# A change to a kernel

A Trainium2 kernel in Tile. Each change is traced through the code before it is run; then its result is given, and at the end why.

## The inputs

From the reference program:

~~~python
D_MODEL = 1024
BATCH = 1
SEQ = 512
DEPTH = 2
HEAD_DIM = 64
N_MEM_HEADS = 4
MEM_WIDTH = N_MEM_HEADS * HEAD_DIM
SEQ_WIDTH = D_MODEL - MEM_WIDTH
N_MEM = 256
ROPE_THETA = 10000.0
DSA_HEADS = SEQ_WIDTH // HEAD_DIM
IDX_HEADS = 8
IDX_DIM = 64
DSA_MAX_TOPK = 256
SPARSE_Q_BLOCK = 32
GLA_HEADS = 4
GLA_DV = SEQ_WIDTH // GLA_HEADS
GLA_DK = GLA_DV // 2
GLA_GATE_RANK = 16
GLA_TAU = 16.0
GLA_CHUNK = 64
N_GROUPS = 4
EXPERTS_PER_GROUP = 8
EXPERT_TOPK = 2
EXPERT_FF = 256
ALPHA = (2 * DEPTH) ** 0.25
BETA = (8 * DEPTH) ** -0.25
LN_EPS = 1e-5
RMS_EPS = 1e-6
N_DSA_LAYERS = (DEPTH + 1) // 2
N_GLA_LAYERS = DEPTH // 2
DSA_SPLITS = [SEQ_WIDTH, SEQ_WIDTH, SEQ_WIDTH, IDX_HEADS * IDX_DIM, IDX_DIM, IDX_HEADS, MEM_WIDTH]
GLA_SPLITS = [GLA_HEADS * GLA_DK, GLA_HEADS * GLA_DK, SEQ_WIDTH, SEQ_WIDTH, GLA_GATE_RANK, MEM_WIDTH]
DSA_IN_WIDTH = sum(DSA_SPLITS)
GLA_IN_WIDTH = sum(GLA_SPLITS)
kernel_name = "hybrid_dsa_gla_memory_hmoe_deepnorm"
~~~

The reference program's inputs, by name, type and shape:

~~~text
x: float32 [1, 512, 1024]
mem: float32 [1, 256, 1024]
positions: int32 [1, 512]
dsa_w_in: float32 [1, 1024, 3144]
dsa_idx_k_g: float32 [1, 64]
dsa_idx_k_b: float32 [1, 64]
gla_w_in: float32 [1, 1024, 2576]
gla_w_gate: float32 [1, 16, 384]
gla_b_gate: float32 [1, 384]
gla_norm_g: float32 [1, 192]
w_mem_kv: float32 [2, 1024, 512]
w_out: float32 [2, 1024, 1024]
ln1_g: float32 [2, 1024]
ln1_b: float32 [2, 1024]
ln2_g: float32 [2, 1024]
ln2_b: float32 [2, 1024]
moe_w_group: float32 [2, 1024, 4]
moe_b_group: float32 [2, 4]
moe_w_router: float32 [2, 4, 1024, 8]
moe_b_router: float32 [2, 4, 8]
moe_w13: float32 [2, 4, 8, 1024, 512]
moe_w2: float32 [2, 4, 8, 256, 1024]
~~~

## The kernel

This version passes the check below. Parts that the changes do not touch are left out, as marked.

~~~python
import itertools
import math
from contextlib import ExitStack, contextmanager, nullcontext
import numpy as np
import concourse.bass as bass
import concourse.tile as tile
from concourse import mybir
from concourse._compat import with_exitstack
F32 = mybir.dt.float32
F32R = mybir.dt.float32r
BF16 = mybir.dt.bfloat16
I32 = mybir.dt.int32
# ... lines 13 to 15 left out
P = 128
S = 512
NT = S // P
D = 1024
KD = D // P
HD = 64
# ... lines 22 to 24 left out
NMEM = 256
MEM_H = 4
GH, GDK, GDV, GR = 4, 96, 192, 16
GATE_TAU = 16.0
NE = 32
FF = 256
CAP = 64
QE = 4
NBLK = S // CAP - 1
MAXBLK = 16
# ... lines 35 to 43 stand in the diff
SP = ()
CORD = 1
CPIN = 0
FILL = 1
FPIN = 0
# ... lines 49 to 62 left out
C_QI, C_KI, C_WI, C_QM = 2304, 2816, 2880, 2888
TWO_PI = 2.0 * math.pi
ARENA = 44 * 1024 + 128
CONST_COLS = {}
def _const_pack():
    cols, off = [], 0
    def add(name, a):
        nonlocal off
        a = np.asarray(a, np.float32).reshape(P, -1)
        CONST_COLS[name] = (off, a.shape[1])
        off += a.shape[1]
        cols.append(a)
    p = np.arange(P)
    add("ident", np.eye(P))
    add("before", p[:, None] < p[None, :])
    add("cum", (p[:, None] <= p[None, :]) / GATE_TAU)
    add("iota", np.broadcast_to(np.arange(1, S + 1), (P, S)))
    add("tok", np.arange(NT)[None, :] * P + p[:, None] + 1)
    add("rev", np.broadcast_to(NE - np.arange(NE), (P, NE)))
    add("blk", np.broadcast_to(1000 - np.arange(NE * NBLK), (P, NE * NBLK)))
    add("blk0", np.broadcast_to(np.arange(NE) * NBLK, (P, NE)))
    add("blk64", np.broadcast_to(np.arange(1, NBLK + 1) * CAP, (P, NBLK)))
    j = np.arange(0, HD, 2, dtype=np.float32)
    inv = (np.float32(10000.0) ** (-j / np.float32(HD))).astype(np.float32)
    add("inv", np.broadcast_to(inv, (P, HD // 2)))
    ii = np.arange(32)
    jj = p % 32
    masks = []
    for b in (16, 8, 4, 2, 1):
        m = (jj[:, None] // (2 * b) == ii[None, :] // (2 * b)) & (jj[:, None] % (2 * b) < b) & (ii[None, :] % (2 * b) >= b)
        masks.append(m)
    masks.append(jj[:, None] == ii[None, :])
    add("masks", np.stack(masks, 1))
    return np.concatenate(cols, 1)
CONSTS = _const_pack()
class Block:
    def __init__(self, arena, off, n):
        self.arena, self.off, self.n, self.aps = arena, off, n, {}
    def v(self, *shape, dt=F32, parts=P, at=0):
        n = math.prod(shape)
        if dt not in self.aps:
            self.aps[dt] = self.arena.place(self.off, self.n, dt)
        ap = self.aps[dt][:parts, at:at + n]
        if len(shape) > 1:
            names = "abcd"[:len(shape)]
            ap = ap.rearrange(f"p ({' '.join(names)}) -> p {' '.join(names)}",
                              **{c: k for c, k in zip(names[:-1], shape[:-1])})
        return ap
    def free(self):
        self.arena.put(self)
class Arena:
    UNIT = 32
    def __init__(self, nc, n):
        self.nc, self.count, self.now = nc, 0, 0
        self.base = -(-nc.sbuf_base // 32) * 32
        nc.alloc_sbuf_tensor("arena", [P, n + 8], F32)
        self.age = np.zeros(n // self.UNIT, np.int64)
        self.used = np.zeros(n // self.UNIT, bool)
    def place(self, off, n, dt):
        self.count += 1
# ... lines 123 to 141 stand in the diff
        return Block(self, i * self.UNIT, u * self.UNIT)
    def many(self, count, n, low=False):
        try:
            a = self.get(count * n, low)
        except MemoryError:
            if count == 1:
                raise
            return self.many(count // 2, n, low) + self.many(count - count // 2, n, low)
        return [Block(self, a.off + j * n, n) for j in range(count)]
    def parts(self, count, n, least):
        def some(n):
            try:
                return [self.get(n)]
# ... lines 155 to 158 left out
        used = self.used.copy()
        try:
            return [some(n) for _ in range(count)]
        except MemoryError:
            self.used = used
    def room(self):
        return int((~self.used).sum()) * self.UNIT
    def put(self, b):
        self.now += 1
        i, u = b.off // self.UNIT, b.n // self.UNIT
        assert self.used[i:i + u].all()
        self.used[i:i + u] = False
        self.age[i:i + u] = self.now
class Ring:
    def __init__(self, arena, n, count):
        self.blocks = arena.many(count, n)
    def next(self):
        self.blocks.append(self.blocks.pop(0))
        return self.blocks[-1]
    def free(self, n=None):
        for _ in range(n or len(self.blocks)):
            self.blocks.pop(0).free()
class Mix:
    SK = 6
    def __init__(self, arena):
        self.arena, self.tiles, self.cols = arena, None, {}
    def alloc(self):
        b = self.arena.many(2 * NT, self.SK * P, low=True)
        self.tiles = [b[2 * i:2 * i + 2] for i in range(NT)]
    def rows(self, k):
        if k < self.SK:
            if self.tiles is None:
                self.alloc()
            return [self.at(k, i) for i in range(NT)]
        if k not in self.cols:
            self.cols[k] = [self.arena.get(S, low=True) for _ in range(2)]
        return [tuple(b.v(S, dt=F32R) for b in self.cols[k])]
    def at(self, k, i):
        if k < self.SK:
            return tuple(self.tiles[i][j].v(P, dt=F32R, at=k * P) for j in range(2))
        return tuple(b.v(P, dt=F32R, at=i * P) for b in self.cols[k])
def run(steps, n=None):
    r = None
    for r in itertools.islice(steps, n):
        pass
    return r
class Trunk:
    def __init__(self, ctx, tc, ins, out, dbg=None, stop=None):
        self.ctx, self.tc, self.nc = ctx, tc, tc.nc
        self.ins, self.out, self.dbg, self.stop = ins, out, dbg or {}, stop
# ... lines 209 to 211 left out
    def pools(self):
        tc, ctx = self.tc, self.ctx
        e = ctx.enter_context
        self.const = e(tc.tile_pool(name="const", bufs=1))
        self.ar = Arena(self.nc, ARENA)
        self.pp = e(tc.tile_pool(name="pp", bufs=1))
        self.sm = e(tc.tile_pool(name="sm", bufs=3))
        self.ps = e(tc.tile_pool(name="ps", bufs=1, space=bass.MemoryType.PSUM))
        self.dram = e(tc.tile_pool(name="dram", bufs=1, space=bass.MemoryType.DRAM))
    @contextmanager
    def phase(self, name):
        with self.tc.tile_pool(name=name, bufs=2, reuse_waits="tile") as p:
            self.wk = p
            yield
    @contextmanager
    def in_order(self):
        bb = self.nc.cur_bb
        ins = bb.bb.instructions
        last = ins[-1]
        yield
        assert self.nc.cur_bb is bb
        start = next(k for k in reversed(range(len(ins))) if ins[k] is last) + 1
        prev = {}
        for i in ins[start:]:
# ... lines 236 to 239 left out
    def mm(self, shape, dt=F32):
        return self.ps.tile(shape, dt, name="mm", tag="mm", bufs=2)
    def sc(self, shape, dt=F32):
        return self.ps.tile(shape, dt, name="sc", tag="sc", bufs=2)
    def tr(self, shape, dt=F32):
        return self.ps.tile(shape, dt, name="tr", tag="tr", bufs=2)
    def pv(self, shape, dt=F32):
        return self.ps.tile(shape, dt, name="pv", tag="pv", bufs=2)
    def c(self, name):
        o, n = CONST_COLS[name]
        return self.cpack[:, o:o + n]
# ... lines 251 to 260 stand in the diff
    def split_pieces(self, view, n, kp=2):
        return [self.split_piece(view, n, q, kp) for q in range(KD // kp)]
    def piece(self, pieces, k, c0=0, c1=None):
        hi, lo, n, kp = pieces[k // pieces[0][3]]
        at = (k % kp) * n + c0
        w = (n if c1 is None else c1) - c0
        return hi.v(w, dt=F32R, at=at), lo.v(w, dt=F32R, at=at)
    def free_pieces(self, pieces):
        for hi, lo, _, _ in pieces:
            hi.free()
            lo.free()
    def mm3(self, ps, a, b):
        for k in range(KD):
            ah, al = a(k)
            bh, bl = b(k)
            self.nc.tensor.matmul(ps, ah, bh, start=(k == 0), stop=False)
            self.nc.tensor.matmul(ps, ah, bl, start=False, stop=False)
            self.nc.tensor.matmul(ps, al, bh, start=False, stop=(k == KD - 1))
# ... lines 279 to 285 stand in the diff
        self.before_b = self.const.tile([P, P], BF16, name="before_b")
        nc.vector.tensor_copy(self.before_b, self.c("before"))
        self.masks = self.const.tile([P, 6, 32], I32, name="masks")
        nc.vector.tensor_copy(self.masks.rearrange("p a b -> p (a b)"), self.c("masks"))
        self.eps = self.const.tile([P, 2], F32, name="eps")
        nc.gpsimd.memset(self.eps[:, 0:1], LN_EPS)
        nc.gpsimd.memset(self.eps[:, 1:2], RMS_EPS)
    def bcast_row(self, src, dst, eng=None):
        n = dst.shape[-1]
        ap = bass.AP(tensor=src.tensor, offset=src.offset, ap=[[0, P], [1, n]])
        return (eng or self.nc.scalar).dma_start(dst, ap)
    NORMS = ("ln1_g", "ln1_b", "ln2_g", "ln2_b")
    def load_norms(self, layer):
        self.rows = self.ar.get(D, low=True)
        for j, n in enumerate(self.NORMS):
            self.nc.sync.dma_start(self.rows.v(D)[32 * j:32 * j + 1], self.ins[n][layer][None, :])
    def spread_norm(self, name, dst):
        j = 32 * self.NORMS.index(name)
        self.nc.gpsimd.partition_broadcast(dst, self.rows.v(D)[j:j + 1])
    def rope_tables(self):
# ... lines 306 to 312 stand in the diff
        ang, nn, r, q = (tmp.v(n, at=j * n) for j in range(4))
        for i in range(NT):
            nc.vector.tensor_scalar(ang[:, i * 32:(i + 1) * 32], self.c("inv"), pf[:, i:i + 1], None, op0=OP.mult)
        nc.vector.tensor_scalar(nn, ang, 1.0 / TWO_PI, None, op0=OP.mult)
        big = 1.5 * 2.0 ** 23
        nc.vector.tensor_scalar(nn, nn, big, big, op0=OP.add, op1=OP.subtract)
        rest, parts = TWO_PI, []
        for _ in range(3):
            m, ex = math.frexp(rest)
            c = math.ldexp(math.floor(m * 256.0) / 256.0, ex)
            parts.append(c)
            rest -= c
        parts.append(rest)
        cur = ang
        for c in parts:
# ... lines 328 to 332 left out
        nc.vector.tensor_scalar(q, q, -1.0, math.pi / 2, op0=OP.mult, op1=OP.add)
        self.rope_b = self.ar.get(4 * n, low=True)
        self.ropeC = self.rope_b.v(NT, 2, 32)
        self.ropeS = self.rope_b.v(NT, 2, 32, at=2 * n)
# ... lines 337 to 342 left out
        tmp.free()
    def rope(self, src, nh, i):
        nc = self.nc
        if nh > 1:
            raw = self.wk.tile([P, nh * HD], F32, name="rope0", tag="rope0")
# ... lines 348 to 354 stand in the diff
        eng = nc.gpsimd if nh == 6 and self.half in RP else nc.vector
        eng.tensor_mul(t1.rearrange("p (h d) -> p h d", h=nh), src.rearrange("p (h d) -> p h d", h=nh), cb)
        for u in range(2):
            sb = self.ropeS[:, i, u, :][:, None, :].to_broadcast([P, nh, 32])
            nc.vector.tensor_mul(t24[:, :, u, :], s4[:, :, 1 - u, :], sb)
        nc.gpsimd.tensor_add(t1, t1, t2)
        return t1
    def transposes(self, srcs):
        t = self.tr([P, 4, P])
        for j, s in enumerate(srcs):
# ... lines 365 to 368 left out
    def mem_kv(self, layer):
        wv = self.ins["w_mem_kv"][layer].rearrange("(k p) c -> p k c", p=P)
        m = self.split_pieces(self.ins["memT"], NMEM, kp=4)
        kv = self.ar.get(4 * NMEM, low=True)
        kmT, vm = kv.v(2, NMEM), kv.v(2, NMEM, at=2 * NMEM)
        for half, dst in enumerate((kmT, vm)):
            w = self.split_pieces(wv[:, :, half * 256:(half + 1) * 256], 256)
            a, b = (m, w) if half else (w, m)
            for j in range(2):
                ps = self.mm([P, 512])
                self.mm3(ps[:, :NMEM], lambda k: self.piece(a, k, j * P, (j + 1) * P), lambda k: self.piece(b, k))
                self.copy_act(dst[:, j, :], ps[:, :NMEM])
                if j:
                    self.free_pieces(w)
                    if half:
                        self.free_pieces(m)
                yield kv, kmT, vm
    def softmax_rows(self, s_ap, n, bias, pr, pool=False):
# ... lines 387 to 390 left out
        if bias is not None:
            src = self.wk.tile([P, 512], F32, name="smask", tag="smask")
            nc.vector.tensor_tensor_reduce(out=src[:, :n], in0=s_ap, in1=bias, scale=1.0, scalar=-3.0e38,
# ... lines 394 to 399 left out
        nc.scalar.activation(pr, src, AF.Exp, bias=nm, scale=0.125, accum_out=sm)
# ... lines 401 to 406 left out
    def put_mixed(self, ps, mix, k):
        at = 0
        for h, l in mix.rows(k):
            n = h.shape[-1]
            self.copy_act(h, ps[:, at:at + n])
            self.nc.vector.tensor_sub(l, ps[:, at:at + n], h.bitcast(F32))
            at += n
    def attend_start(self):
        self.pr, self.pt = Ring(self.ar, 512, 3), Ring(self.ar, 512, 4)
    def attend_end(self):
        self.pr.free()
        self.pt.free()
    def attend(self, hp, q, k, vcol, nkeys, bias, mix, kmix):
        nc = self.nc
        o = self.pv([P, 512])
        for i in range(NT):
            nk = nkeys(i)
            pts = []
            for s in range(2):
# ... lines 426 to 428 left out
                self.softmax_rows(ps[:, :nk * P], nk * P, bias[i] if bias else None, pr[:, :nk * P],
                                  (s if bias else None) in SP)
# ... lines 431 to 433 left out
                pts.append(pt)
            for j in range(nk):
                for s in range(2):
                    nc.tensor.matmul(o[s * HD:(s + 1) * HD, i * P:(i + 1) * P], vcol(j, s), pts[s][:, j, :],
                                     start=(j == 0), stop=(j == nk - 1))
            if i == NT - 1:
                self.put_mixed(o, mix, kmix)
            yield
    def mem_attention(self, qmT, kmT, vm, mix):
        for j in range(2):
# ... lines 444 to 463 stand in the diff
            bh, bl = self.piece(w, k)
            for i, ps in enumerate(pss):
                ah, al = self.piece(x, k, i * P, (i + 1) * P)
                self.nc.tensor.matmul(ps[:, :n], ah, bh, start=(k == 0), stop=False)
                self.nc.tensor.matmul(ps[:, :n], ah, bl, start=False, stop=False)
# ... lines 469 to 471 left out
    def finish(self, lag=0):
        while len(self.later) > lag:
            f = self.later.pop(0)
            if f:
                f()
    def indexer(self, qiT, kiT, wi, bias, acc_b):
        nc = self.nc
        nc.gpsimd.memset(bias[0], 0.0)
        nc.gpsimd.affine_select(bias[0], bias[0], pattern=[[-1, P]], compare_op=OP.is_ge, fill=NEG, base=0,
                                channel_multiplier=1)
        for i in range(1, NT):
            n = (i + 1) * P
            acc = acc_b.v(n, at=(0, 0, 2, 5)[i] * P)
            for h in range(IDX_H):
                j, s = divmod(h, 2)
                ps = self.sc([P, 512])
                nc.tensor.matmul(ps[:, :n], qiT[s * HD:(s + 1) * HD, j, i * P:(i + 1) * P],
                                 kiT[s * HD:(s + 1) * HD, :n], start=True, stop=True)
                if h == 0:
                    nc.vector.tensor_scalar(acc, ps[:, :n], 0.0, wi[:, i, h:h + 1], op0=OP.max, op1=OP.mult)
                else:
                    t = self.wk.tile([P, 512], F32, name="sct", tag="smask")
# ... lines 494 to 505 left out
            nc.vector.tensor_scalar(bias[i], acc, TAKEN_T, NEG, op0=OP.is_ge, op1=OP.mult)
            self.dump(f"bias{i}", bias[i])
    def clear(self, Y, quarter):
        zb = self.ar.get(D)
        self.nc.gpsimd.memset(zb.v(D), 0.0)
        yv = Y.rearrange("(m p) f -> p m f", p=P)
        self.nc.scalar.dma_start(yv[:, 2 * quarter:2 * quarter + 2, :], zb.v(D)[:, None, :].to_broadcast([P, 2, D]))
        zb.free()
    def dsa_layer(self, Y):
        nc, tc, ar = self.nc, self.tc, self.ar
        wv = self.ins["dsa_w_in"][0].rearrange("(k p) c -> p k c", p=P)
# ... lines 517 to 534 stand in the diff
                r = self.rope(ps, 4, i)
                def fin():
                    t = self.transposes([r[:, j * P:(j + 1) * P] for j in range(2)])
# ... lines 538 to 544 stand in the diff
            nc.vector.bn_stats(st, ps[:, 0:HD])
            nc.vector.bn_aggr(mv, st)
            rstd = self.sm.tile([P, 1], F32, name="krs")
            nc.scalar.activation(rstd, mv[:, 1:2], AF.Sqrt, bias=self.eps[:, 0:1])
            nc.vector.reciprocal(rstd, rstd)
            kn = self.wk.tile([P, HD], F32, name="kn")
            nc.vector.tensor_scalar(kn, ps[:, 0:HD], mv[:, 0:1], rstd, op0=OP.subtract, op1=OP.mult)
            nc.vector.tensor_mul(kn, kn, kg)
            nc.vector.tensor_add(kn, kn, kb)
            r = self.rope(kn, 1, i)
            kd = kds.next().v(2, HD)
            nc.gpsimd.tensor_copy(kd[:, 0, :], r)
            nc.gpsimd.tensor_copy(kd[:, 1, :], r)
            nc.vector.tensor_scalar(wi[:, i, :], ps[:, HD:HD + IDX_H], (IDX_H ** -0.5) * (HD ** -0.5), None, op0=OP.mult)
            qm = qms.next().v(256)
            self.copy_act(qm, ps[:, 72:328])
            def fin():
                t = self.transposes([kd.rearrange("p a b -> p (a b)"), qm[:, 0:P], qm[:, P:2 * P]])
                self.copy_act(kiT[:, i * P:(i + 1) * P], t[:, 0, :])
                self.copy_act(qmT[:, :, i * P:(i + 1) * P], t[:, 1:3, :])
# ... lines 565 to 573 stand in the diff
        acc_b = ar.get(9 * P, low=True)
        choice = self.indexer(qiT, kiT, wi, bias, acc_b)
        def got_qk(dst, half):
            def f(i, ps):
                r = self.rope(ps, 6, i)
                def fin():
                    t = self.transposes([r[:, j * P:(j + 1) * P] for j in range(3)])
                    self.copy_act(dst[:, 3 * half:3 * half + 3, i * P:(i + 1) * P], t[:, 0:3, :])
                return fin
            return f
        def got_v(half):
            def f(i, ps):
# ... lines 586 to 594 stand in the diff
                               lambda j, s: v[:, j, (2 * hp + s) * HD:(2 * hp + s + 1) * HD], lambda i: i + 1, bias,
                               mix, hp)
        self.attend_start()
        memory = self.mem_attention(qmT, kmT, vm, mix)
        early = itertools.chain(*(pair(hp) for hp in range(3)))
        def steps(c, m, e):
            def f():
                run(choice, c)
                run(memory, m)
                if e:
                    run(choice)
                    run(early, e)
            return f
        for half in range(2):
# ... lines 609 to 623 stand in the diff
        if not KV1A:
            self.prefetch(0, 2)
        for hp in range(3, 6):
            p = pair(hp)
            for _ in range(2):
                self.kv = run(kv1, 1) or getattr(self, "kv", None)
# ... lines 630 to 636 stand in the diff
        nc = self.nc
        self.gT = gT = self.pp.tile([P, 2, KD], F32, name="gT")
        nc.sync.dma_start(gT, self.ins["ln1T"][layer])
        wr = self.pp.tile([P, KD, 36], F32, name="wr")
        nc.sync.dma_start(wr, self.ins["wr"][layer])
        br = self.pp.tile([P, 36], F32, name="br")
        self.bcast_row(self.ins["br"][layer], br, nc.sync)
# ... lines 644 to 650 left out
    def post_mixer(self, layer, mix, xsrc, mixer):
        nc, ar, wk = self.nc, self.ar, self.wk
        wr, br = self.router
        lg = self.routing_start()
        wv = self.ins["w_out"][layer].rearrange("(k p) c -> p k c", p=P)
        xb = ar.many(NT, D)
        for i in range(NT):
            nc.sync.dma_start(xb[i].v(D), xsrc[:, i, :])
        N = 256
        st = wk.tile([P, NT, D // N, 6], F32, name="lst", bufs=1)
        def project(c, i, w):
            ps = self.mm([P, 512])
            self.mm3(ps[:, :N], lambda k: mix.at(k, i),
                     lambda k: self.piece(w, k))
            xa = xb[i].v(N, at=c * N)
            nc.vector.scalar_tensor_tensor(xa, xa, ALPHA, ps[:, :N], op0=OP.mult, op1=OP.add)
            nc.vector.bn_stats(st[:, i, c, :], xa)
        def norm(i):
            x = xb[i].v(D)
            mv = self.sm.tile([P, 2], F32, name="lmv")
            nc.vector.bn_aggr(mv, st[:, i])
            rstd = self.sm.tile([P, 1], F32, name="lrs")
            nc.scalar.activation(rstd, mv[:, 1:2], AF.Sqrt, bias=self.eps[:, 0:1])
# ... lines 674 to 676 left out
        def turn(i):
            x = xb[i].v(D)
            xT = xTs[i] = wk.tile([P, KD, P], F32, name="x1T", bufs=2)
# ... lines 680 to 685 left out
        def logits(i):
# ... lines 687 to 691 left out
            self.copy_act(hi[i], x)
            nc.gpsimd.tensor_sub(lo[i], x, hi[i].bitcast(F32))
        NC = D // N
        load = lambda c: self.split_pieces(wv[:, :, c * N:(c + 1) * N], N, kp=4)
        ws = [load(0), load(1)]
        done = 0
        if mixer:
            run(mixer, MIX0)
            for i in range(NT):
                project(0, i, ws[0])
                project(1, i, ws[1])
                run(mixer, 1)
            run(mixer)
# ... lines 705 to 707 left out
        for c in range(NC):
            if c == done == 2:
                for j in range(2):
                    self.free_pieces(ws[j])
                    ws.append(load(2 + j))
                ws = ws[2:]
                self.prefetch(layer, keep=1024)
            if c < done:
                continue
            w = ws.pop(0)
            if c < NC - 1:
# ... lines 719 to 721 left out
                if not done and c + 2 < NC:
                    ws.append(load(c + 2))
                continue
            hb, hi, lo = [], [], [b.v(D, dt=F32R) for b in xb]
            self.prefetch(layer)
            with self.in_order():
                for i in range(NT + 3):
                    if i < NT:
                        project(c, i, w)
                        norm(i)
                        for b in mix.tiles[i]:
                            b.free()
                        hb.append(ar.get(D))
                        hi.append(hb[i].v(D, dt=F32R))
# ... lines 736 to 744 left out
        for h, l in mix.cols.values():
            h.free()
            l.free()
        return xb, hb, hi, lo
# ... lines 749 to 784 left out
    def routing_rows(self):
        nc, wk, pp, sm = self.nc, self.wk, self.pp, self.sm
# ... lines 787 to 859 left out
    def load_expert(self, layer, e, to=None):
# ... lines 861 to 868 left out
        for src, part in ((s13[:, 0:4], bs[0]), (s13[:, 4:8], bs[1]), (s2, bs[2])):
            at = 0
# ... lines 871 to 885 left out
    def expert_hidden(self, xe, e4, w13):
        nc, wk = self.nc, self.wk
# ... lines 888 to 899 left out
    def gather(self, q, hi, lo, meanwhile=()):
        nc, wk = self.nc, self.wk
        W = QE * CAP
        oh = wk.tile([P, NT, W], F32R, name="oh", bufs=1)
        for i, n in ((0, 2), (2, 1), (3, 1)) if not q else ((0, 2), (2, 2)):
            ins = nc.vector.tensor_tensor(oh[:, i:i + n].rearrange("p i (e c) -> p i e c", e=QE),
# ... lines 906 to 913 left out
        def products(k, tiles=range(NT)):
# ... lines 915 to 940 left out
        pi = self.pv([P, QE // 2, 2, 3])
# ... lines 942 to 960 left out
    def moe(self, layer, hi, lo, hb, xb, Y, done):
        nc, wk, ar = self.nc, self.wk, self.ar
# ... lines 963 to 965 left out
        for q in range(NQ):
            xe, wt, idx = got
            for j in range(QE // 2):
# ... lines 969 to 1034 left out
                st = nc.gpsimd.indirect_dma_start(
# ... lines 1036 to 1040 left out
    def overflow(self, layer, hi, lo, Y):
        nc, tc, wk = self.nc, self.tc, self.wk
# ... lines 1043 to 1045 left out
        with tc.For_i(0, count, 1) as n:
# ... lines 1047 to 1066 left out
            pi = self.pv([P, 512])
# ... lines 1068 to 1089 left out
        nc, ar = self.nc, self.ar
# ... lines 1091 to 1103 left out
        nc, ar = self.nc, self.ar
# ... lines 1105 to 1122 left out
    def combine(self, layer, hb, spread, done):
        nc, ar, sm = self.nc, self.ar, self.sm
# ... lines 1125 to 1131 left out
        st = {}
# ... lines 1133 to 1210 left out
        for blk in (*hb, gb, sqb):
            blk.free()
    def gla_x(self):
        nc = self.nc
        xT = [(self.ar.get(2 * S), self.ar.get(2 * S), S, 2) for _ in range(4)]
        def fill(i, x2):
            for h in range(2):
                t = self.transposes([x2[:, (4 * h + j) * P:(4 * h + j + 1) * P] for j in range(4)])
                for q in range(2):
                    hb, lb = xT[2 * h + q][0:2]
                    a = hb.v(2, S, dt=F32R)[:, :, i * P:(i + 1) * P]
                    self.copy_act(a, t[:, 2 * q:2 * q + 2, :])
                    nc.vector.tensor_sub(lb.v(2, S, dt=F32R)[:, :, i * P:(i + 1) * P], t[:, 2 * q:2 * q + 2, :],
                                         a.bitcast(F32))
        return xT, fill
    def gla_layer(self, x, kv, Y):
        nc, ar, wk = self.nc, self.ar, self.wk
        kv_b, kmT, vm = kv
        wv = self.ins["gla_w_in"][0].rearrange("(k p) c -> p k c", p=P)
        GW = GH * GDK
        wg = wk.tile([GR + 1, GW], F32, name="wg", bufs=1)
        nc.scalar.dma_start(wg, self.ins["wg"])
        ng = wk.tile([P, GDV], F32, name="ng", bufs=1)
        self.bcast_row(self.ins["gla_norm_g"], ng)
        qmT_b = ar.get(2 * S, low=True)
        qmT = qmT_b.v(2, S)
        a1T_b = ar.get(S)
        a1T = a1T_b.v(S, parts=GR + 1)
        gt_b = ar.get(NT * GW)
        gt = gt_b.v(NT, GW)
        az_b = ar.get(NT * GW)
        az = az_b.v(NT, GW)
        def got_misc(i, ps):
            a1 = wk.tile([P, GR + 1], F32, name="a1", bufs=3)
            nc.gpsimd.memset(a1[:, GR:GR + 1], 1.0)
            nc.vector.tensor_copy(a1[:, 0:GR], ps[:, 0:GR])
            qm = wk.tile([P, 256], F32, name="qm", bufs=3)
# ... lines 1248 to 1259 left out
        self.in_proj(wv, 2304, GR + 256, x, got_misc)
        self.finish()
        nc.scalar.activation(az, az, AF.Exp)
        nc.scalar.activation(az, az, AF.Ln, bias=1.0)
        nc.vector.tensor_sub(gt, gt, az)
        az_b.free()
        a1T_b.free()
        kT_b, qT_b, bT_b = (ar.get(GH * S, low=True) for _ in range(3))
        kT, qT, bT = (b.v(GH, S, parts=GDK) for b in (kT_b, qT_b, bT_b))
        def got_qk(dst, scale):
            def f(i, ps):
                r = wk.tile([P, GW], F32, name="qk_s", tag="qk_s", bufs=3)
                nc.scalar.activation(r, ps, AF.Copy, scale=scale)
                def fin():
                    t = self.transposes([r[:, h * GDK:(h + 1) * GDK] for h in range(GH)])
                    nc.vector.tensor_copy(dst[:, :, i * P:(i + 1) * P], t[:GDK])
                return fin
            return f
        mix = Mix(ar)
        self.attend_start()
        memory = self.mem_attention(qmT, kmT, vm, mix)
        self.in_proj(wv, 384, 384, x, got_qk(kT, 1.0), lambda: run(memory, 1))
        self.in_proj(wv, 0, 384, x, got_qk(qT, GDK ** -0.5), lambda: run(memory, 1))
        run(memory)
        self.attend_end()
        qmT_b.free()
        kv_b.free()
        for i in range(NT):
            ps = self.pv([P, GH, P])
            for h in range(GH):
                nc.tensor.matmul(ps[:GDK, h, :], gt[:, i, h * GDK:(h + 1) * GDK], self.c("cum"), start=True, stop=True)
            nc.vector.tensor_copy(bT[:, :, i * P:(i + 1) * P], ps[:GDK])
        gt_b.free()
        self.finish()
        self.dump("bT", bT)
        atT_b = ar.get(GH * NT * P)
        atT = atT_b.v(GH, NT, P)
        intra = self.gla_intra(kT, qT, bT, atT)
        next(intra)
        v_b = ar.get(NT * 768, low=True)
        v = v_b.v(NT, 768)
        def got_v(half):
            def f(i, ps):
                self.copy_act(v[:, i, half * 384:(half + 1) * 384], ps)
            return f
        def got_r(half):
            def f(i, ps):
                d = sr[:, i, half * 384:(half + 1) * 384]
                nc.scalar.activation(d, ps, AF.Silu)
                d3 = d.rearrange("p (h d) -> p h d", h=2)
                nc.gpsimd.tensor_mul(d3, d3, ng[:, None, :].to_broadcast([P, 2, GDV]))
            return f
        for half in range(2):
            self.in_proj(wv, 768 + half * 384, 384, x, got_v(half), lambda: run(intra, 1))
        sr_b = ar.get(NT * 768, low=True)
# ... lines 1315 to 1323 stand in the diff
        nc.scalar.activation(kl, kl, AF.Exp)
        nc.vector.tensor_mul(kl, kl, kT)
        nc.scalar.activation(qb, bT, AF.Exp)
        el = wk.tile([GDK, GH * NT], F32, name="el", bufs=1)
        nc.vector.tensor_copy(el, qb.rearrange("p h (i t) -> p (h i) t", i=NT)[:, :, P - 1])
        nc.gpsimd.tensor_mul(qb, qb, qT)
        for b in (kT_b, qT_b, bT_b):
            b.free()
        def states():
            for i in range(NT - 1):
                t = self.tr([P, GH, P])
                kd = wk.tile([P, GH, GDK], F32, name="kdt", tag="qk_s", bufs=3)
                for h in range(GH):
                    nc.tensor.transpose(t[:, h, 0:GDK], kl[:, h, i * P:(i + 1) * P], self.ident[:GDK, :GDK])
                self.copy_act(kd, t[:, :, 0:GDK])
                for a in range(2):
                    d = self.pv([P, 2, GDV])
                    for hh in range(2):
                        h = 2 * a + hh
# ... lines 1343 to 1351 stand in the diff
        steps = states()
        self.in_proj(wv, 1920, 384, x, got_r(1), lambda: run(steps, 1))
        run(steps)
        kl_b.free()
        for quarter in range(4):
# ... lines 1357 to 1363 stand in the diff
        for i in range(NT):
            og = wk.tile([P, 768], F32, name="og")
            for a in range(2):
                o = self.sc([P, 2, GDV])
# ... lines 1368 to 1374 stand in the diff
                sq = wk.tile([P, GDV], F32, name="sq", bufs=1)
                for hh in range(2):
                    nc.scalar.activation(sq, o[:, hh, :], AF.Square, accum_out=ss[:, hh:hh + 1])
                nc.scalar.activation(ss, ss, AF.Sqrt, bias=self.eps[:, 1:2], scale=1.0 / GDV)
                nc.vector.reciprocal(ss, ss)
                for hh in range(2):
                    h = 2 * a + hh
                    nc.vector.scalar_tensor_tensor(og[:, h * GDV:(h + 1) * GDV], o[:, hh, :], ss[:, hh:hh + 1],
                                                   sr[:, i, h * GDV:(h + 1) * GDV], op0=OP.mult, op1=OP.mult)
            for g0, n in ((0, 4), (4, 2)):
                t = self.transposes([og[:, (g0 + j) * P:(g0 + j + 1) * P] for j in range(n)])
                for j in range(n):
                    h, l = mix.at(g0 + j, i)
                    self.copy_act(h, t[:, j, :])
                    nc.vector.tensor_sub(l, t[:, j, :], h.bitcast(F32))
            yield
        for b in blocks:
            b.free()
    def gla_intra(self, kT, qT, bT, atT):
        nc, ar = self.nc, self.ar
        nc.gpsimd.memset(atT, 0.0)
        ad_b = ar.get(GH * NT * 32)
        ad = ad_b.v(GH * NT, 32)
        nc.gpsimd.memset(ad, 0.0)
        sizes = (64, 32, 16, 8, 4, 2, 1, 0)
        room = [ar.get(GH * S) for _ in range(IBUF)]
        def factors(li, B):
            f_b = room[li % IBUF]
            f = f_b.v(GH, S, parts=GDK)
            halves = lambda t: t.rearrange("p h (n u b) -> p (h n) u b", u=2, b=B)
            bv, fv, kv, qv = (halves(t) for t in (bT, f, kT, qT))
            n = GH * S // (2 * B)
            ref = bv[:, :, 0, B - 1:B].to_broadcast([GDK, n, B])
# ... lines 1408 to 1413 left out
        def products(li, B, kk, qq):
            if B == 64:
                pps = [self.sc([64, 2, NT, 64]) for _ in range(2)]
                for h in range(GH):
# ... lines 1418 to 1420 left out
                for a, pp in enumerate(pps):
                    nc.vector.tensor_copy(atT[0:64, 2 * a:2 * a + 2, :, 64:128], pp)
            elif B == 32:
                ps = self.sc([P, GH, NT, 32])
                for h in range(GH):
# ... lines 1426 to 1430 left out
                for c in (0, 2):
                    nc.vector.tensor_copy(atT[c * 32:(c + 1) * 32, :, :, (c + 1) * 32:(c + 2) * 32],
                                          ps[c * 32:(c + 1) * 32])
            else:
                ps = self.sc([P, GH, NT, 32])
                for h in range(GH):
# ... lines 1437 to 1441 left out
                nc.vector.copy_predicated(ad, self.masks[:, li - 2, None, :].to_broadcast([P, GH * NT, 32]),
                                          ps.rearrange("p h i b -> p (h i) b"))
        waiting = []
        for li, B in enumerate(sizes):
            f = factors(li, B) if B else None
            waiting.append((li, B, kT if f is None else f, qT if f is None else f))
# ... lines 1448 to 1453 left out
        for b in room:
            b.free()
        for c in range(4):
            self.copy_act(atT[c * 32:(c + 1) * 32, :, :, c * 32:(c + 1) * 32].rearrange("p h i b -> p (h i) b"),
                          ad[c * 32:(c + 1) * 32])
        ad_b.free()
        self.dump("atT", atT)
    def run(self):
        nc = self.nc
        self.pools()
        self.nload, self.loaded = [0, 0], {}
        self.later = []
        xsrc = self.ins["x"].rearrange("(i p) d -> p i d", p=P)
        x2d = self.dram.tile([S, D], F32, name="x2d")
        Y = [self.dram.tile([2 * S, D], F32, name="Y", tag=f"Y{layer}") for layer in range(2)]
        with self.phase("dsa"):
            mix, mixer = self.dsa_layer(Y[0])
        for layer in range(2):
            with self.phase(f"post{layer}"):
                xb, hb, hi, lo = self.post_mixer(layer, mix, xsrc, mixer)
                self.xe = Ring(self.ar, D, 4)
                self.load_norms(layer)
                self.prefetch(layer)
            if self.stop == f"route{layer}":
                return
            with self.phase(f"moe{layer}"):
                if layer:
                    def done(i, x):
                        nc.scalar.dma_start(self.out[i * P:(i + 1) * P, :], x)
                else:
                    def done(i, x):
                        if not i:
                            self.next = self.gla_x()
                        self.next[1](i, x)
                        nc.scalar.dma_start(x2d[i * P:(i + 1) * P, :], x)
                self.moe(layer, hi, lo, hb, xb, Y[layer], done)
            if self.stop == f"x2_{layer}":
                return
            if layer == 0:
                with self.phase("gla"):
                    mix, mixer = self.gla_layer(self.next[0], self.kv, Y[1])
                xsrc = x2d.rearrange("(i p) d -> p i d", p=P)
@with_exitstack
def trunk_kernel(ctx: ExitStack, tc: tile.TileContext, ins, out, dbg=None, stop=None):
    Trunk(ctx, tc, ins, out, dbg, stop).run()
def layout(inp):
    f = lambda a: np.ascontiguousarray(a)
    g = {k: np.asarray(v) for k, v in inp.items()}
    x, mem = g["x"][0], g["mem"][0]
    r = {
        "x": f(x),
        "xT": f(x.T.reshape(KD, P, S).transpose(1, 0, 2)),
        "memT": f(mem.T.reshape(KD, P, NMEM).transpose(1, 0, 2)),
        "pos": f(g["positions"][0].reshape(NT, P).T),
        "consts": f(CONSTS),
    }
    for n in ("dsa_w_in", "dsa_idx_k_g", "dsa_idx_k_b", "gla_w_in", "gla_norm_g", "w_mem_kv", "w_out",
              "ln1_g", "ln1_b", "ln2_g", "ln2_b"):
        r[n] = f(g[n])
    r["ln1T"] = f(np.stack([g["ln1_g"], g["ln1_b"]], 1).reshape(2, 2, KD, P).transpose(0, 3, 1, 2))
    r["wg"] = f(np.concatenate([g["gla_w_gate"][0], g["gla_b_gate"]], 0))
    wr = np.concatenate([g["moe_w_group"], g["moe_w_router"].transpose(0, 2, 1, 3).reshape(2, D, NE)], 2)
    r["wr"] = f(wr.reshape(2, KD, P, 36).transpose(0, 2, 1, 3))
    r["br"] = f(np.concatenate([g["moe_b_group"], g["moe_b_router"].reshape(2, NE)], 1))
# ... lines 1518 to 1521 left out
def build(nc, arrays, dbg_shapes=None, stop=None):
    ins = {n: nc.dram_tensor("in_" + n, a.shape, mybir.dt.from_np(a.dtype), kind="ExternalInput").ap()
           for n, a in arrays.items()}
    out = nc.dram_tensor("out_0_dram", (S, D), F32, kind="ExternalOutput").ap()
# ... lines 1526 to 1536 left out
~~~

## The check

Each version is built for the chip and then run in the instruction-level simulator with its race detector on. The run must end, and the outputs must be finite and agree with the reference within bounds. A version can fail by a data race, a semaphore race, a deadlock, NaN or inf, wrong values, a read of memory that it has not written, or a refusal by the build. The simulator fills memory that was never written with NaN and refuses most reads of bytes that still belong to an earlier tile. Tile gives a tile its slot at its first write; tiles of one tag take their slots in the order in which the code first writes them, while other ready work may be reordered; a deadlock over slots is found when the kernel is built. The race detector takes semaphore waits and drains, with what follows from them, as order. Queue order serves between TensorE's matmuls and transposes, except in the row-tile case below; on another engine it does not order a compute instruction's write after an earlier compute instruction's read, whatever the distance. It also counts as data races, when nothing orders them, two engines on one PSUM bank and 32-partition quadrant, reads included; two matmuls from different row tiles of one tiling mode into one bank and quadrant; and two Pool instructions in which different Q7 cores both read or both write the same 16 partitions, the cores being counted from each operand's start partition. A wait on an engine's compute instruction covers its earlier compute instructions. Most reads of SBUF or PSUM bytes last written under another tensor's name are refused, padding included.

## Change 1, to the kernel above

~~~diff
--- before.py
+++ after.py
@@ -35,9 +35,11 @@
 OVF_AT = (2, 0)
 LIST_AT = (0, 0)
 LAG = 2
+LAGS = ((5, 5, 3, 3), (3, 2, 2, 2))
 UNG = 1
 IBUF = 2
-IS = ((5, 0, 0), (5, 0, 0), (6, 1, 0), (6, 1, 0), (0, 0, 1), (0, 0, 2))
+KVC = 5
+IS = ((4, 0, 0), (4, 0, 0), (4, 1, 0), (4, 1, 0), (0, 0, 1), (0, 0, 2))
 KV1A = 1
 PL = (0, 0, 0, 0, 0, 0)
 RP = ()
@@ -123,19 +125,14 @@
         return self.nc.alloc_sbuf_tensor_at(f"blk{self.count}", [P, n], dt, offset=self.base + 4 * off).ap()
     def get(self, n, low=False):
         u = -(-n // self.UNIT)
-        for step in (min(64, u & -u), 1):
-            best = None
-            for i in range(0, len(self.used) - u + 1, step):
-                if self.used[i:i + u].any():
-                    continue
-                k = (0 if low else int(self.age[i:i + u].max()), i)
+        best = None
+        edge = np.flatnonzero(np.diff(np.concatenate(([True], self.used, [True])).astype(int)))
+        for lo, hi in zip(edge[::2], edge[1::2]):
+            for i in sorted({*range(lo, hi - u + 1, u), *range(hi - u, lo - 1, -u)}):
+                k = (0 if low else int(self.age[i:i + u].max()), int(i))
                 if best is None or k < best:
                     best = k
-                if low:
-                    break
-            if best is not None:
-                break
-        else:
+        if best is None:
             raise MemoryError(f"{n} of {self.room()} free")
         i = best[1]
         self.used[i:i + u] = True
@@ -251,10 +248,10 @@
     def split(self, raw, hi, lo, eng=None):
         self.nc.scalar.activation(hi, raw, AF.Copy)
         (eng or self.nc.vector).tensor_sub(lo, raw, hi.bitcast(F32))
-    def split_piece(self, view, n, q, kp=2):
+    def split_piece(self, view, n, q, kp=2, to=None):
         raw = self.ar.get(kp * n)
         self.nc.sync.dma_start(raw.v(kp, n), view[:, kp * q:kp * (q + 1), :])
-        hi, lo = self.ar.get(kp * n), self.ar.get(kp * n)
+        hi, lo = to or (self.ar.get(kp * n), self.ar.get(kp * n))
         self.split(raw.v(kp * n), hi.v(kp * n, dt=F32R), lo.v(kp * n, dt=F32R))
         raw.free()
         return hi, lo, n, kp
@@ -279,7 +276,7 @@
     def load_consts(self):
         nc = self.nc
         self.cpack = self.const.tile([P, CONSTS.shape[1]], F32, name="cpack")
-        nc.scalar.dma_start(self.cpack, self.ins["consts"])
+        nc.sync.dma_start(self.cpack, self.ins["consts"])
         self.ident = self.c("ident")
         self.ones_b = self.const.tile([P, P], BF16, name="ones_b")
         nc.gpsimd.memset(self.ones_b, 1.0)
@@ -306,7 +303,7 @@
         nc = self.nc
         n = NT * 32
         pi = self.pp.tile([P, NT], I32, name="pos_i")
-        nc.scalar.dma_start(pi, self.ins["pos"])
+        nc.sync.dma_start(pi, self.ins["pos"])
         pf = self.pp.tile([P, NT], F32, name="pos_f")
         nc.vector.tensor_copy(pf, pi)
         tmp = self.ar.get(4 * n)
@@ -348,7 +345,7 @@
             self.copy_act(raw, src)
             src = raw
         s4 = src.rearrange("p (h u d) -> p h u d", h=nh, u=2)
-        t1 = self.wk.tile([P, nh * HD], F32, name="rope1", tag="rope1", bufs=3)
+        t1 = self.wk.tile([P, nh * HD], F32, name="rope1", tag="rope1", bufs=4)
         t2 = self.wk.tile([P, nh * HD], F32, name="rope2", tag="rope2", bufs=1)
         t24 = t2.rearrange("p (h u d) -> p h u d", h=nh, u=2)
         cb = self.ropeC[:, i].rearrange("p u d -> p (u d)")[:, None, :].to_broadcast([P, nh, HD])
@@ -444,20 +441,21 @@
             yield from self.attend(
                 j, lambda s: qmT[s * HD:(s + 1) * HD, j, :], lambda s: kmT[s * HD:(s + 1) * HD, j, :],
                 lambda m, s: vm[:, m, (2 * j + s) * HD:(2 * j + s + 1) * HD], lambda i: 2, None, mix, 6 + j)
-    def in_proj(self, wview, c0, n, x, consume, between=None, w=None):
+    def in_proj(self, wview, c0, n, x, consume, between=None, w=None, lags=(LAG,) * NT):
         w = w or self.split_pieces(wview[:, :, c0:c0 + n], n)
         for i in range(NT):
             ps = self.mm([P, 512])
             self.mm3(ps[:, :n], lambda k: self.piece(x, k, i * P, (i + 1) * P), lambda k: self.piece(w, k))
             self.later.append(consume(i, ps[:, :n]))
-            self.finish(LAG)
+            self.finish(lags[i])
             if between:
                 between()
         self.free_pieces(w)
     def first_proj(self, xview, wview, c0, n):
         x, w = [], []
+        blocks = self.ar.many(8, 2 * S)
         for q in range(4):
-            x.append(self.split_piece(xview, S, q))
+            x.append(self.split_piece(xview, S, q, to=blocks[2 * q:2 * q + 2]))
             w.append(self.split_piece(wview[:, :, c0:c0 + n], n, q))
         pss = [self.pv([P, 512]) if i < 2 else self.sc([P, 512]) for i in range(NT)]
         for k in range(KD):
@@ -517,18 +515,18 @@
         with self.in_order():
             x, pss = self.first_proj(self.ins["xT"], wv, C_KI, 328)
             self.load_consts()
+            kgb = ar.get(2 * HD, low=True)
+            kg, kb = kgb.v(HD), kgb.v(HD, at=HD)
+            self.bcast_row(self.ins["dsa_idx_k_g"], kg, nc.sync)
+            self.bcast_row(self.ins["dsa_idx_k_b"], kb, nc.sync)
             w = self.split_pieces(wv[:, :, C_QI:C_QI + 256], 256)
             self.rope_tables()
-        kgb = ar.get(2 * HD, low=True)
-        kg, kb = kgb.v(HD), kgb.v(HD, at=HD)
-        self.bcast_row(self.ins["dsa_idx_k_g"], kg)
-        self.bcast_row(self.ins["dsa_idx_k_b"], kb)
         qmT_b = ar.get(2 * S, low=True)
-        bias_b = [ar.get((i + 1) * P, low=True) for i in range(NT)]
+        bias_b = ar.get(10 * P, low=True)
         qiT_b, kiT_b = ar.get(4 * S), ar.get(S)
         qiT, kiT = qiT_b.v(4, S), kiT_b.v(S)
         qmT = qmT_b.v(2, S)
-        bias = [b.v((i + 1) * P) for i, b in enumerate(bias_b)]
+        bias = [bias_b.v((i + 1) * P, at=i * (i + 1) // 2 * P) for i in range(NT)]
         wi = self.pp.tile([P, NT, IDX_H], F32, name="wi")
         def got_qi(half):
             def f(i, ps):
@@ -538,7 +536,7 @@
                     self.copy_act(qiT[:, 2 * half:2 * half + 2, i * P:(i + 1) * P], t[:, 0:2, :])
                 return fin
             return f
-        qms, kds = Ring(ar, 256, 3), Ring(ar, P, 3)
+        qms, kds = Ring(ar, 256, 4), Ring(ar, P, 4)
         def got_misc(i, ps):
             st = self.sm.tile([P, 6], F32, name="kst")
             mv = self.sm.tile([P, 2], F32, name="kmv")
@@ -565,9 +563,8 @@
             return fin
         for i, ps in enumerate(pss):
             self.later.append(got_misc(i, ps[:, :328]))
-            self.finish(LAG)
         for half in range(2):
-            self.in_proj(wv, C_QI + half * 256, 256, x, got_qi(half), w=None if half else w)
+            self.in_proj(wv, C_QI + half * 256, 256, x, got_qi(half), w=None if half else w, lags=LAGS[half])
         self.finish()
         for b in (kgb, qms, kds):
             b.free()
@@ -586,9 +583,9 @@
                 self.copy_act(v[:, i, half * 384:(half + 1) * 384], ps)
             return f
         mix = Mix(ar)
-        kv_b, kmT, vm = run(self.mem_kv(0))
+        for kv_b, kmT, vm in self.mem_kv(0):
+            run(choice, KVC)
         kT_b, qT_b, v_b = (ar.get(6 * S, low=True) for _ in range(3))
-        mix.alloc()
         kT, qT, v = kT_b.v(6, S), qT_b.v(6, S), v_b.v(NT, 768)
         def pair(hp):
             return self.attend(hp, lambda s: qT[s * HD:(s + 1) * HD, hp, :], lambda s: kT[s * HD:(s + 1) * HD, hp, :],
@@ -609,15 +606,17 @@
             self.half = half
             self.in_proj(wv, 768 + half * 384, 384, x, got_qk(kT, half), steps(*IS[3 * half]))
             self.in_proj(wv, half * 384, 384, x, got_qk(qT, half), steps(*IS[3 * half + 1]))
+            if half:
+                run(choice)
+                run(memory)
+                for b in (self.rope_b, qiT_b, kiT_b, acc_b, qmT_b, kv_b):
+                    b.free()
+                mix.alloc()
             self.in_proj(wv, 1536 + half * 384, 384, x, got_v(half), steps(*IS[3 * half + 2]))
             self.finish()
             self.clear(Y, 2 * half)
             self.clear(Y, 2 * half + 1)
         self.free_pieces(x)
-        run(choice)
-        run(memory)
-        for b in (self.rope_b, qiT_b, kiT_b, acc_b, qmT_b, kv_b):
-            b.free()
         self.load_router(0)
         kv1 = self.mem_kv(1) if KV1A else iter(())
         run(early)
@@ -630,7 +629,7 @@
                 run(p, 2)
         self.kv = run(kv1) or getattr(self, "kv", None)
         self.attend_end()
-        for b in (qT_b, kT_b, v_b, *bias_b):
+        for b in (qT_b, kT_b, v_b, bias_b):
             b.free()
         return mix, None
     def load_router(self, layer):
@@ -1315,9 +1314,9 @@
         sr = sr_b.v(NT, 768)
         self.in_proj(wv, 1536, 384, x, got_r(0), lambda: run(intra, 1))
         run(intra)
-        qb_b, kl_b, st_b = ar.get(GH * S), ar.get(GH * S), ar.get(NT * GH * GDV)
+        qb_b, kl_b, st_b = ar.get(GH * S), ar.get(GH * S), ar.many(NT - 1, GH * GDV)
         qb, kl = (b.v(GH, S, parts=GDK) for b in (qb_b, kl_b))
-        st = st_b.v(NT, GH, GDV, parts=GDK)
+        st = [None] + [b.v(GH, GDV, parts=GDK) for b in st_b]
         bt4 = bT.rearrange("p h (i t) -> p (h i) t", i=NT)
         kl4 = kl.rearrange("p h (i t) -> p (h i) t", i=NT)
         nc.vector.tensor_sub(kl4, bt4[:, :, P - 1:P].to_broadcast([GDK, GH * NT, P]), bt4)
@@ -1343,9 +1342,9 @@
                         nc.tensor.matmul(d[:GDK, hh, :], kd[:, h, :], v[:, i, h * GDV:(h + 1) * GDV],
                                          start=True, stop=True)
                         if i == 0:
-                            nc.vector.tensor_copy(st[:, 1, h, :], d[:GDK, hh, :])
+                            nc.vector.tensor_copy(st[1][:, h, :], d[:GDK, hh, :])
                         else:
-                            nc.vector.scalar_tensor_tensor(st[:, i + 1, h, :], st[:, i, h, :],
+                            nc.vector.scalar_tensor_tensor(st[i + 1][:, h, :], st[i][:, h, :],
                                                            el[:, h * NT + i:h * NT + i + 1], d[:GDK, hh, :],
                                                            op0=OP.mult, op1=OP.add)
                 yield
@@ -1357,7 +1356,7 @@
             self.clear(Y, quarter)
         self.free_pieces(x)
         self.load_router(1)
-        return mix, self.gla_out(mix, atT, v, qb, st, sr, (qb_b, atT_b, v_b, sr_b, st_b))
+        return mix, self.gla_out(mix, atT, v, qb, st, sr, (qb_b, atT_b, v_b, sr_b, *st_b))
     def gla_out(self, mix, atT, v, qb, st, sr, blocks):
         nc, wk = self.nc, self.wk
         mix.alloc()
@@ -1368,7 +1367,7 @@
                 for hh in range(2):
                     h = 2 * a + hh
                     if i:
-                        nc.tensor.matmul(o[:, hh, :], qb[:, h, i * P:(i + 1) * P], st[:, i, h, :], start=True, stop=False)
+                        nc.tensor.matmul(o[:, hh, :], qb[:, h, i * P:(i + 1) * P], st[i][:, h, :], start=True, stop=False)
                     nc.tensor.matmul(o[:, hh, :], atT[:, h, i, :], v[:, i, h * GDV:(h + 1) * GDV],
                                      start=(i == 0), stop=True)
                 ss = self.sm.tile([P, 2], F32, name="ss")
~~~

### Trace

1. The hunks in order.
   - Constants: `LAGS` and `KVC` are new, and the first four `IS` rows change.
   - `Arena.get` scans free runs instead of aligned steps.
   - `split_piece` gains `to`.
   - The consts and pos DMAs move from the scalar queue to sync.
   - `rope1` goes from 3 to 4 bufs.
   - `in_proj` gains `lags`. `first_proj` takes eight blocks from one `many`.
   - `kgb` and its two row loads move inside `in_order`, onto sync. `bias` becomes four slices of one block.
   - The `qms` and `kds` rings grow to 4, and `finish(LAG)` leaves the misc loop.
   - `mem_kv(0)` is interleaved with `choice`.
   - `mix.alloc()` and the frees move into `if half:`.
   - GLA `st` becomes three blocks.

2. `Arena.get`. With `[True]` on both ends, the diff is non-zero at each edge, so even/odd edges pair up as free runs [lo, hi). For a run shorter than u, `range(lo, hi-u+1, u)` and `range(hi-u, lo-1, -u)` are both empty. Otherwise every candidate lies wholly inside the run. No used unit can be handed out. `low` still gives the lowest index through the key (0, i).

3. `first_proj`. Each x piece needs kp*n = 2*512 = 1024 words, which equals `2 * S`. `blocks[2q:2q+2]` is a list of two, so `hi, lo = to or (...)` unpacks. `split` writes both blocks before any matmul reads them. Sound.

4. Loads on sync. `kg` and `kb` are written by `self.bcast_row(..., nc.sync)` before `got_misc` reads them. A plain DMA from SP is legal. The semaphores are Tile's, and consts are loaded before `rope_tables` uses `inv`.

5. `later` and its buffers. Do four unfinished misc tiles overrun a ring?
   - Four `got_misc` calls take four distinct `qms`/`kds` blocks, so a ring of 4 suffices.
   - Half 0, i=0: 5 pending, limit 5, none run. i=1: 6 to 5, misc0 runs. i=2: 6 to 3, misc1 to misc3 run. i=3: 4 to 3, qi0 runs.
   - The most live `rope1` tiles is qi0 to qi3, which is four of four slots.
   - Half 1, i=0 writes a fifth qi tile into qi0's slot, and qi0's transposes were already emitted. i=1 takes qi1's slot, whose `fin` ran at i=0.
   - Misc `rope1` tiles are copied to `kd` at once.
   No slot deadlock arises. The extra slot is 6*64*4 = 1536 bytes per partition. The pool total cannot be formed, because other tiles are in omitted lines.

6. `bias`. Offsets i(i+1)/2*128 are 0, 128, 384 and 768, with lengths 128, 256, 384 and 512. The end is 1280 = 10*P. The slices are disjoint and share one tensor name. Closed.

7. `for kv_b, kmT, vm in self.mem_kv(0): run(choice, KVC)`. The generator yields four times and frees its pieces before the yields that follow them. `choice` reads `qiT`, `kiT` and `wi`, all finished earlier. Running an exhausted generator is harmless.

8. `mix.alloc()`. It used to precede every attention step. It now stands after the half 1 q projection. Does anything touch mix rows 0 to 5 earlier?
   - half=1 uses `IS[3]` = (4,1,0) for k and `IS[4]` = (0,0,1) for q.
   - With e=1, `steps` does `run(choice)` and then `run(early, 1)`.
   - `in_proj` calls `between()` once for each of NT=4 tiles, so `early` advances four times before the `if half:` block.
   - `early` begins with `pair(0)`, which is `attend` with kmix=0. Its loop has one `yield` per i in the printed lines. The counts agree: 4 steps here plus 2*4 with `IS[5]` = (0,0,2) make 12, exactly three pairs.

9. Trips of `early`. Calls 1 to 3 do i=0, 1, 2. The fourth does i=3, meets `if i == NT - 1: self.put_mixed(o, mix, kmix)`, and so calls `mix.rows(0)`. There `if self.tiles is None: self.alloc()` fires, since the early alloc is gone. Set A of eight 768-word blocks is taken, and columns 0 to 127 of each receive head pair 0.

10. After that `in_proj` returns, `if half:` runs `mix.alloc()` unconditionally. `alloc` has no guard: it takes eight more blocks and does `self.tiles = [...]`. Set B replaces set A. Set A is neither freed nor referenced again. Pairs 1 to 5 write `at(k, i)` for k=1..5 into set B. No printed line writes k=0 again, because `early` has passed `pair(0)` and the later loop is `range(3, 6)`.

11. Consumer. `post_mixer` runs `self.mm3(ps[:, :N], lambda k: mix.at(k, i), ...)` for k = 0..7. At k=0 the stationary operand is columns 0 to 127 of set B's hi and lo blocks. Those bytes were never written under set B's names: they either hold what the freed `qiT`, `kv` or weight blocks left there, or were never written. The first matmul of the first `project` reads them, on every schedule.

12. Does the build stop first for lack of space?
   - At the fourth `early` step, in words: x 8192, kT/qT/v 9216, w 6144, rings 3584, mix columns 2048, rope/qi/ki/acc/qm/kv 6272, bias 1280. That is 36736, and set A makes 42880 of 45184. The earlier code held the same set there. `many` can halve down to single 768-word blocks.
   - Freeing w and the 6272 leaves 30464, and set B makes 36608. The v weights plus a 768 staging block make 43520. This also fits by total.
   - The 6144 leaked words then stay for the whole kernel. Whether expert loading and GLA absorb that depends on `load_expert` and prefetch, which are largely omitted. A MemoryError is possible but not shown.

13. The moved frees. `run(choice)` and `run(memory)` precede them. Pending `fin` closures use only `r` and `dst`, and `rope_b` is read in `consume`, already emitted. Fine.

14. GLA `st`. `st = [None] + [...]` gives indices 1 to 3. `states` writes st[1], st[2], st[3], and `gla_out` reads st[i] for i≥1. `many(3, 768)` blocks are 24 units each and each is freed. Sound.

15. Weighing. The ring, lag, bias and state changes hold. The double allocation is certain: head pair 0's mixed rows go to an abandoned set, and the output projection reads set B's unwritten columns. The expected first failure is that refused read. The main rival is the build running out of arena space because of the 6144 leaked words, which omitted lines decide.

Verdict before the run: it reads memory that it has not written, or goes out of bounds (chance of passing: 4 in 100).

### Result

The version read memory that it had not written, or went out of bounds.

~~~text
RuntimeError: Attempt to read data for sbuf tensor blk192_2696 (id: 515) accessed memory that's potentially conflicting with
  - blk169_2130 (line 125, id: 400)
~~~

## Trying a fix

Steps 9 to 11 found it: `blk192_2696` is likely set B's first hi block, read at k=0; `blk169_2130` likely a q-weight staging block. A repair must give `mix` one set. Moving pair 0 behind `mix.alloc()` keeps the change's late placement; guarding `alloc` would not.

~~~diff
--- before.py
+++ after.py
@@ -40,5 +40,5 @@
 IBUF = 2
 KVC = 5
-IS = ((4, 0, 0), (4, 0, 0), (4, 1, 0), (4, 1, 0), (0, 0, 1), (0, 0, 2))
+IS = ((4, 0, 0), (4, 0, 0), (4, 1, 0), (4, 1, 0), (4, 0, 0), (0, 0, 3))
 KV1A = 1
 PL = (0, 0, 0, 0, 0, 0)
~~~

No early step now precedes `mix.alloc()`, so rows 0 to 5 all enter one set. The v projection calls `between` four times, and 4*3 = 12 steps finish three pairs. `choice` is drained in `if half:` before them. Dropping set A leaves 6144 more words free. The remaining risk is that different placements change how later requests fit or how prefetch behaves, in omitted lines, or that a numeric or race fault was hidden behind the refused read. Chance of passing: 84 in 100.

The patched version passed the check.

The run confirms that the refused read is gone once pair 0 waits for `mix.alloc()`; it does not test the larger first entry of `IS[4]` alone, and the patched version was not run on a chip. The patch cures the fault. It gives up the overlap of four early attention steps with the half 1 q projection. `alloc` still has no guard; an early return there is another place to mend.

## Why change 1 failed

The rule comes from the stated check: most reads of bytes last written under another tensor's name are refused. In the DSA layer before the change, `mix.alloc()` stood before every attention step, so the allocation inside `rows` never came first.

By the code a chip would be harmed too (not run): the output projection would multiply stale bytes in place of head pair 0, and the set holding the real result is lost.

The trace in hindsight. The forecast was right, by the right cause. Steps 8 to 11 decided it and hold. The counts of step 8, the word totals of step 12, the `later` queue in step 5 and the bias offsets in step 6 come out the same when recounted.

Step 11 left open whether the bytes were stale or never written; the message's earlier block points to stale. Step 12's doubt about arena space is settled: a version is built whole before it is run, and the run reached this read, so the build found room despite the 6144 leaked words. The patched version does not leak them.

To carry over. When an explicit allocation is moved later in a kernel that also allocates on first use, run the interleaved generators by hand to see whether the first use now comes before it. Where it does, the explicit call must not allocate a second set.
